# Two-layer adaptive-norm transformer with four mixers and top-2 routed experts

A Trainium2 kernel in raw Bass, and a series of changes to it. Each change is traced through the code, then its result is given.

Each engine runs its own instruction stream, and named semaphores with counted waits order the streams. The sync engine streams weight pieces into the slots of `ring`, the Tensor engine multiplies into eight PSUM banks, and the Vector and Scalar engines copy results out. In each norm but the last the Tensor engine transposes `xn` into banks 4 to 7, and Vector and Scalar scale the chunks into `hT`, each from its own banks. After routing, a loop of `rounds` trips gathers up to 128 tokens for one expert into banks 4 and 5, fills `xsT` from them, runs the expert, and scatters `ys` through banks 0 to 3 into `yacc`. The one-hot tables `sel01` and `selg` are rewritten by Vector each round.

## The inputs

The reference program's inputs, by name, type and shape:

~~~text
x: float32 [1, 256, 1024]
c: float32 [1, 1024]
w_ada: float32 [2, 1024, 6144]
b_ada: float32 [2, 6144]
g_mix: float32 [2, 1024]
w_in: float32 [2, 1024, 3656]
g_heads: float32 [2, 16, 64]
w_out: float32 [2, 1024, 1024]
g_ffn: float32 [2, 1024]
w_ff_gate: float32 [1, 1024, 2816]
w_ff_up: float32 [1, 1024, 2816]
w_ff_down: float32 [1, 2816, 1024]
w_router: float32 [1, 1024, 8]
w_exp_gate: float32 [1, 8, 1024, 3584]
w_exp_up: float32 [1, 8, 1024, 3584]
w_exp_down: float32 [1, 8, 3584, 1024]
g_final: float32 [1024]
~~~

## The kernel

This version passes the check below. Parts that the changes do not touch are left out, as marked.

~~~python
from contextlib import ExitStack
import numpy as np
import concourse.bass as bass
from concourse import mybir
F32 = mybir.dt.float32
I32 = mybir.dt.int32
U32 = mybir.dt.uint32
ALU = mybir.AluOpType
ACT = mybir.ActivationFunctionType
AX_X = mybir.AxisListType.X
P = 128
T = 256
D = 1024
KC = D // P
DEPTH = 2
HD = 64
NH = 4
MIX = 4
QKV = 3 * NH * HD
IH = 8
DSA_K = T // 4
FF = 2816
NE = 8
FE = 3584
EXTRA = 3
NR_MAX = NE + EXTRA
EPS = 1e-6
CW = 512
SLOTS = 7
FJ = -(-FF // CW)
EJ = FE // CW
BIG = 1e30
ARENA = 8800
TAKEN = -3e38
SQ = P + T
ALIBI = 12
C_IDENT, C_TRIU, C_NEGTRI, C_NEGONES, C_ONES, C_SLOT = (i * P for i in range(6))
C_STICK = 6 * P
C_CAUSAL = C_STICK + SQ
C_IOTA = C_CAUSAL + SQ
C_DESC = C_IOTA + NE
C_END = C_DESC + NE
ADA = 6 * D // CW
GATES = (4, 5, 10, 11)
# ... lines 45 to 64 left out
STREAM = stream()
ROUND = [x for j in range(EJ + 2) for x in
         ([("g", j), ("u", j)] if j < EJ else []) + ([("d", j - 2)] if j >= 2 else [])]
PLACE = {key: (i % SLOTS, i // SLOTS) for i, key in enumerate(STREAM)}
BASE = len(STREAM)
PER = len(ROUND) // SLOTS
assert len(ROUND) % SLOTS == 0
RPLACE = {key: ((BASE + i) % SLOTS, (BASE + i) // SLOTS) for i, key in enumerate(ROUND)}
def ada_after(l, at):
    i = STREAM.index(at) + 1
    out = []
    while i < len(STREAM) and STREAM[i][0] == "ada":
        out.append(STREAM[i])
        i += 1
    return out
ADA_ORDER = [k for k in STREAM if k[0] == "ada"]
ADA_NO = {k: n for n, k in enumerate(ADA_ORDER)}
# ... lines 82 to 107 left out
def build(nc, x, c, w_ada, b_ada, g_mix, w_in, g_heads, w_out, g_ffn, w_ff_gate, w_ff_up, w_ff_down,
          w_router, w_exp_gate, w_exp_up, w_exp_down, g_final, ctab_in, btab_in, out):
    with ExitStack() as ctx:
        def sb(name, shape, dt=F32):
            return ctx.enter_context(nc.sbuf_tensor(name, shape, dt))
        def sem(name):
            return ctx.enter_context(nc.semaphore(name))
# ... lines 115 to 133 left out
        def part(n):
            At.at += n
            assert At.at <= ARENA
            return arena[:, At.at - n:At.at]
# ... lines 138 to 163 left out
        ys = part(D)
        yacc = part(2 * D).rearrange("p (b n) -> p b n", b=2)
        sel01 = part(T).rearrange("p (b n) -> p b n", b=2)
        selg = part(T).rearrange("p (b n) -> p b n", b=2)
# ... lines 168 to 182 left out
        nxf = part(4)
        wr = part(KC * NE).rearrange("p (c e) -> p c e", c=KC)
        route_i = sb("route_i", [P, 4], I32)
        gfin = bt[:, 0:3, :].rearrange("p a n -> p (a n)")[:, 0:D]
        bank = [ctx.enter_context(nc.psum_tensor(f"bank{i}", [P, CW], F32)) for i in range(8)]
        full = [sem(f"full{i}") for i in range(SLOTS)]
        s_const, s_tab, s_x, s_rows = sem("const_in"), sem("tables_in"), sem("x_in"), sem("rows_in")
        s_wr, s_gfin, s_out = sem("router_in"), sem("gfinal_in"), sem("out_done")
        setup_t, setup_c = sem("setup_transposed"), sem("setup_copied")
        cond_r = sem("cond_ready")
        acc_r, ada_p, ada_c = sem("ada_sums"), sem("ada_product"), sem("ada_copied")
        ss_r, sq_r, xn_r = sem("square_sums"), sem("root"), sem("xn_ready")
        tr_p, tr_v, tr_a = sem("transposed"), sem("transposed_copied_v"), sem("transposed_copied_a")
        proj_p, proj_c = sem("projected"), sem("projected_copied")
        is_p, is_a, is_v = sem("index_scores"), sem("index_relu"), sem("index_sum")
        z_p, z_v, sp_r = sem("stick_scores"), sem("stick_scores_copied"), sem("stick_softplus")
        ze_a = sem("stick_exp_ln")
        suf_p, stT_v, stA_a = sem("stick_suffix"), sem("stick_log_weights"), sem("stick_weights")
        s_p, n_v, e_a = sem("scores"), sem("biased_scores"), sem("exponentials")
        pt_p, pt_c = sem("weights_transposed"), sem("weights_copied")
        o_p, o_v = sem("mixer_output"), sem("mixer_output_copied")
        hr_v, hq_a, on_v = sem("head_square_sums"), sem("head_roots"), sem("heads_normed")
        wo_p, x_v = sem("mixed"), sem("x_updated")
        gu_p, sg_a, h_v, y_p = sem("gate_up"), sem("silu"), sem("hidden"), sem("ffn_out")
        r_p, r_v, r_a, route_v = sem("router_product"), sem("router_step"), sem("router_exp"), sem("routed")
        sel_v, gat_p, xsT_v, xsT_a = sem("one_hots"), sem("gathered"), sem("gathered_v"), sem("gathered_a")
        sgt_p, sgt_v = sem("scatter_transposed"), sem("scatter_matrix")
        egu_p, esg_a, eh_v = sem("expert_gate_up"), sem("expert_silu"), sem("expert_hidden")
        et_p, et_a, ey_p = sem("expert_hidden_t"), sem("expert_hidden_t_copied"), sem("expert_out")
        ys_a, sct_p, yacc_v = sem("expert_out_copied"), sem("scattered"), sem("y_summed")
        dv, fin_a, fin_v = sem("vector_chain"), sem("final_act"), sem("final_ready")
        ident = ct[:, C_IDENT:C_IDENT + P]
        ones = ct[:, C_ONES:C_ONES + P]
        def slot(key, n, place=PLACE):
            return ring[:, place[key][0], 0:KC * n].rearrange("p (c n) -> p c n", c=KC)
        def slot_rows(key, nr, place=PLACE):
            return ring[:, place[key][0], 0:nr * D].rearrange("p (c n) -> p c n", c=nr)
        def arrived(eng, key):
            s, u = PLACE[key]
            eng.wait_ge(full[s], 16 * (u + 1))
        def released(key):
            kind, l, i = key
            return {"ada": (acc_r, ADA_NO.get(key, 0) + 1), "idxq": (proj_p, 25 * l + 4), "idxkw": (proj_p, 25 * l + 5),
                    "qk": (proj_p, 25 * l + 9 + 5 * i), "v": (proj_p, 25 * l + 10 + 5 * i),
                    "wout": (wo_p, 4 * l + 2 * i + 2), "ffg": (gu_p, min(4 * i + 4, FF // P)),
                    "ffu": (gu_p, min(4 * i + 4, FF // P)), "ffd": (y_p, i + 1)}[kind]
        def norm_no(l, which):
            return 3 * l + which
        def ff_tiles(j):
            return (min(FF, (j + 1) * CW) - j * CW) // P
        block = ctx.enter_context(nc.Block())
        @block.sync
        def _(sp):
# ... lines 236 to 256 left out
            def load(key):
                s, u = PLACE[key]
                n = STREAM.index(key)
                if n >= SLOTS:
                    sp.wait_ge(*released(STREAM[n - SLOTS]))
                src, dst = source(key)
                sp.dma_start(dst, src).then_inc(full[s], 16)
            sp.dma_start(rows[0:96, :], b_ada.rearrange("l (j p) -> (l j) p", p=P)).then_inc(s_rows, 16)
            sp.dma_start(rows[96:112, :], g_mix.rearrange("l (j p) -> (l j) p", p=P)).then_inc(s_rows, 16)
            sp.dma_start(rows[112:128, :], g_ffn.rearrange("l (j p) -> (l j) p", p=P)).then_inc(s_rows, 16)
            sp.dma_start(rows2[0:16, :], g_heads.rearrange("l (j a) d -> (l j) (a d)", a=2)).then_inc(s_rows, 16)
            sp.dma_start(rows2[16:24, :], c.rearrange("a (j p) -> (a j) p", p=P)).then_inc(s_rows, 16)
            sp.dma_start(ct[:, :], ctab_in).then_inc(s_const, 16)
            sp.dma_start(xs[:, :, :], x[0].rearrange("(b p) n -> p b n", p=P)).then_inc(s_x, 16)
            for n, key in enumerate(STREAM):
# ... lines 272 to 274 left out
            def load_piece(r, expert, i, before):
# ... lines 276 to 283 left out
                if what == "d":
                    src = w_exp_down[0, bass.ds(expert, 1), j * CW:(j + 1) * CW, :]
                    dst = slot_rows((what, j), 4, RPLACE)
                else:
                    src = (w_exp_gate if what == "g" else w_exp_up)[0, bass.ds(expert, 1), :, j * CW:(j + 1) * CW]
                    dst = slot((what, j), CW, RPLACE)
                sp.dma_start(dst, src.rearrange("e (c p) n -> p (e c) n", p=P)).then_inc(full[s], 16)
            for i in range(SLOTS):
                load_piece(0, 0, i, True)
            with sp.Fori(0, NE - 1) as r:
                for i in range(SLOTS, len(ROUND)):
                    load_piece(r, r, i, False)
                for i in range(SLOTS):
                    load_piece(r + 1, r + 1, i, False)
            for i in range(SLOTS, len(ROUND)):
                load_piece(NE - 1, NE - 1, i, False)
            sp.wait_ge(n_v, DEPTH * ALIBI)
            sp.dma_start(gfin, g_final.rearrange("(a n) -> a n", a=1).to_broadcast([P, D])).then_inc(s_gfin, 16)
            sp.wait_ge(route_v, 1)
            rounds = sp.value_load(route_i[0:1, 3:4], min_val=NE, max_val=NR_MAX)
            with sp.If(rounds > NE):
                with sp.Fori(NE, rounds) as r:
                    expert = sp.value_load(route_i[0:1, bass.ds(r - NE, 1)], min_val=0, max_val=NE - 1)
                    for i in range(len(ROUND)):
                        load_piece(r, expert, i, False)
            sp.wait_ge(fin_v, 1)
            sp.dma_start(out[0].rearrange("(b p) n -> p b n", p=P), xn[:, :, :]).then_inc(s_out, 16)
            sp.wait_ge(s_out, 16)
        @block.tensor
        def _(pe):
            mm = nc.tensor.matmul
            def ada(key):
                n = ADA_NO[key]
                _, l, i = key
                pe.wait_ge(acc_r, n + 1)
                if n:
                    pe.wait_ge(ada_c, n)
                a = acc[:, :]
                if i in GATES:
                    mm(bank[2][:, :], ones, a, start=True, stop=True)
                    for t in range(4):
                        row = l * 48 + 4 * i + t
                        last = mm(bank[2][:, t * P:(t + 1) * P], ident[:, row:row + 1].to_broadcast([P, P]), rows[:, :],
                                  start=False, stop=True, skip_group_check=True)
                else:
                    for t in range(4):
                        last = mm(bank[2][:, t:t + 1], a[:, t * P:(t + 1) * P], ones[:, 0:1], start=True, stop=True)
                last.then_inc(ada_p, 1)
            def turn(no):
                if no % 3 == 1:
                    pe.wait_ge(on_v, no // 3 + 1)
                else:
                    pe.wait_ge(xn_r, 2 * (no // 3) + (no % 3 == 2) + 1)
                for g in range(4):
                    for cc in range(2):
                        for b in range(2):
                            ch = 2 * g + cc
                            last = nc.tensor.transpose(bank[4 + g][:, cc * T + b * P:cc * T + (b + 1) * P],
                                                       xn[:, b, ch * P:(ch + 1) * P], ident)
                    last.then_inc(tr_p, 1)
            def turned(no):
                pe.wait_ge(tr_v, 4 * (no + 1))
                pe.wait_ge(tr_a, 4 * (no + 1))
            def group(G):
                if G >= 2:
                    pe.wait_ge(proj_c, G - 1)
                return bank[G % 2]
# ... lines 351 to 356 left out
            for l in range(DEPTH):
                def tiles(key, g0, n, w_cols):
                    arrived(pe, key)
                    w = slot(key, w_cols)
                    for t in range(n):
                        G = 25 * l + g0 + t
                        o = group(G)
                        for k in range(KC):
                            last = mm(o[:, 0:T], w[:, k, t * P:(t + 1) * P], hT[:, k, :],
                                      start=(k == 0), stop=(k == KC - 1))
                        last.then_inc(proj_p, 1)
# ... lines 368 to 383 left out
                def project(m):
# ... lines 385 to 389 left out
                    for b in range(2):
                        for k in range(KC):
                            last = mm(o[:, b * T:(b + 1) * T], hT[:, k, b * P:(b + 1) * P], w[:, k, :],
                                      start=(k == 0), stop=(k == KC - 1))
                    last.then_inc(proj_p, 1)
                    for k in ada_after(l, key):
                        ada(k)
                def half(h):
                    return slice(HD * (h % 2), HD * (h % 2) + HD)
                def values(m):
                    return vAB[:, m] if m < 2 else vCD[:, m - 2]
                project(0)
                pe.wait_ge(proj_c, 25 * l + 5)
                for h in range(IH):
                    if h >= 4:
                        pe.wait_ge(is_a, IH * l + h - 3)
                    o = bank[4 + h % 4]
                    mm(o[:, 0:P], iq[half(h), h // 2, 0:P], ik[half(h), 0:P], start=True, stop=True)
                    mm(o[:, P:SQ], iq[half(h), h // 2, P:T], ik[half(h), :], start=True, stop=True).then_inc(is_p, 1)
                project(1)
                for h in range(NH):
                    pe.wait_ge(is_a, IH * l + 5 + h)
                    pe.wait_ge(proj_c, 25 * l + 9)
                    q, k = qkT[half(h), 0, h // 2, :], qkT[half(h), 0, 2 + h // 2, :]
                    mm(bank[4 + h][:, 0:T], k[:, 0:P], q, start=True, stop=True)
                    mm(bank[4 + h][:, T:SQ], k[:, P:T], q[:, P:T], start=True, stop=True).then_inc(z_p, 1)
                project(2)
                for h in range(NH):
                    pe.wait_ge(sp_r, NH * l + h + 1)
                    o = bank[4 + h]
                    mm(o[:, 0:T], ct[:, C_NEGTRI:C_NEGTRI + P], eb[:, h, 0:T], start=True, stop=True)
                    mm(o[:, P:T], ct[:, C_NEGONES:C_NEGONES + P], eb[:, h, T:SQ], start=False, stop=True,
                       skip_group_check=True)
                    mm(o[:, T:SQ], ct[:, C_NEGTRI:C_NEGTRI + P], eb[:, h, T:SQ], start=True, stop=True).then_inc(suf_p, 1)
                def pv(m, h, wt, o):
                    v = values(m)
                    mm(o[:, h * HD:(h + 1) * HD], wt[:, 0:P], v[:, 0, h * HD:(h + 1) * HD], start=True, stop=True)
                    dst = o[:, T + h * HD:T + (h + 1) * HD]
                    mm(dst, wt[:, P:T], v[:, 0, h * HD:(h + 1) * HD], start=True, stop=False)
                    return mm(dst, wt[:, T:SQ], v[:, 1, h * HD:(h + 1) * HD], start=False, stop=True)
                def out_bank(m):
                    if 4 * l + m:
                        pe.wait_ge(o_v, 4 * l + m)
# ... lines 433 to 438 left out
                def score(n):
                    m, h = 1 + n // NH, n % NH
                    N = ALIBI * l + n
                    pe.wait_ge(proj_c, 25 * l + 9 + 5 * m)
                    if n >= 2:
                        pe.wait_ge(n_v, N - 1)
                    else:
                        pe.wait_ge(stT_v, NH * (l + 1))
                    o = bank[4 + n % 2]
                    q, k = qkT[half(h), m % 2, h // 2, :], qkT[half(h), m % 2, 2 + h // 2, :]
                    mm(o[:, 0:P], q[:, 0:P], k[:, 0:P], start=True, stop=True)
                    mm(o[:, P:SQ], q[:, P:T], k, start=True, stop=True).then_inc(s_p, 1)
                def turn_weights(n):
                    N = ALIBI * l + n
                    pe.wait_ge(e_a, N + 1)
                    if n >= 2:
                        pe.wait_ge(pt_c, N - 1)
                    for t in range(3):
                        last = nc.tensor.transpose(bank[6 + n % 2][:, t * P:(t + 1) * P],
                                                   ex[:, n % 2, t * P:(t + 1) * P], ident)
                    last.then_inc(pt_p, 1)
                def apply(n):
                    m, h = 1 + n // NH, n % NH
                    pe.wait_ge(pt_c, ALIBI * l + n + 1)
                    if h == 0:
                        out_bank(m)
                    pv(m, h, pt[:, n % 2, :], bank[3]).then_inc(o_p, 1)
                def softmax_heads(n0, n1):
                    for n in range(n0, n1 + 2):
                        if n < n1:
                            score(n)
                        if n0 <= n - 1 < n1:
                            turn_weights(n - 1)
                        if n - 2 >= n0:
                            apply(n - 2)
# ... lines 474 to 521 left out
            for b in range(2):
                for k in range(KC):
                    last = mm(bank[0][:, b * NE:(b + 1) * NE], hT[:, k, b * P:(b + 1) * P], wr[:, k, :],
                              start=(k == 0), stop=(k == KC - 1))
            last.then_inc(r_p, 1)
            pe.wait_ge(sel_v, 1)
            mm(bank[1][:, 0:NE], ct[:, C_TRIU:C_TRIU + P], chosen[:, 0, :], start=True, stop=True)
            mm(bank[1][:, NE:2 * NE], ones, chosen[:, 0, :], start=True, stop=False)
            mm(bank[1][:, NE:2 * NE], ct[:, C_TRIU:C_TRIU + P], chosen[:, 1, :], start=False, stop=True)
            mm(bank[1][:, 2 * NE:3 * NE], ones, chosen[:, 0, :], start=True, stop=False)
            mm(bank[1][:, 2 * NE:3 * NE], ones, chosen[:, 1, :], start=False, stop=True).then_inc(r_p, 1)
            pe.wait_ge(route_v, 1)
            rounds = pe.value_load(route_i[0:1, 3:4], min_val=NE, max_val=NR_MAX)
            with pe.Fori(0, rounds) as r:
                pe.wait_ge(sel_v, r + 2)
                for k in range(KC):
                    for b in range(2):
                        last = mm(bank[4 + k // 4][:, (k % 4) * P:(k % 4 + 1) * P], xn[:, b, k * P:(k + 1) * P],
                                  sel01[:, b, :], start=(b == 0), stop=(b == 1))
                last.then_inc(gat_p, 1)
                for b in range(2):
                    last = nc.tensor.transpose(bank[6][:, b * P:(b + 1) * P], selg[:, b, :], ident)
                last.then_inc(sgt_p, 1)
                pe.wait_ge(xsT_v, 4 * r + 4)
                pe.wait_ge(xsT_a, 4 * r + 4)
                for j in range(EJ + 2):
                    if j < EJ:
                        if j == 0:
                            pe.wait_ge(yacc_v, 4 * r + 1)
                        if j >= 2:
                            pe.wait_ge(eh_v, EJ * r + j - 1)
                        for a, what in enumerate("gu"):
                            s, u = RPLACE[what, j]
                            pe.wait_ge(full[s], r * (16 * PER) + 16 * (u + 1))
                            w = slot((what, j), CW, RPLACE)
                            for k in range(KC):
                                last = mm(bank[2 * (j % 2) + a][:, :], xsT[:, k, :], w[:, k, :],
                                          start=(k == 0), stop=(k == KC - 1))
                        last.then_inc(egu_p, 1)
                    if 1 <= j <= EJ:
# ... lines 562 to 581 left out
                for b in range(2):
                    for hf in range(2):
                        last = mm(bank[2 * hf + b][:, :], selgT[:, b * P:(b + 1) * P], ys[:, hf * CW:(hf + 1) * CW],
                                  start=True, stop=True)
                last.then_inc(sct_p, 1)
        @block.vector
        def _(ve):
            ts, tt, stt = nc.vector.tensor_scalar, nc.vector.tensor_tensor, nc.vector.scalar_tensor_tensor
            ttr = nc.vector.tensor_tensor_reduce
            count = {}
            def signal(ins, s):
                ins.then_inc(s, 1)
                count[s.name] = count.get(s.name, 0) + 1
            def own(s):
                ve.wait_ge(s, count[s.name])
            def then(ins):
                signal(ins, dv)
                own(dv)
            def ada_sum(key):
# ... lines 601 to 606 left out
                then(ts(acc[:, :], w[:, 0, :], cond[:, 0:1], None, ALU.mult))
                for k in range(1, KC):
                    ins = stt(acc[:, :], w[:, k, :], cond[:, k:k + 1], acc[:, :], ALU.mult, ALU.add)
                    if k < KC - 1:
                        then(ins)
                    else:
                        signal(ins, acc_r)
            def ada_take(key):
                _, l, i = key
                ve.wait_ge(ada_p, ADA_NO[key] + 1)
                if i in GATES:
                    if l:
                        own(x_v)
                    dst = gates[:, GATES.index(i) // 2, (i % 2) * CW:(i % 2 + 1) * CW]
                    signal(nc.vector.tensor_copy(dst, bank[2][:, :]), ada_c)
                    return
                part = mcol[:, l, 4 * i:4 * i + 4]
                ins = tt(part, bank[2][:, 0:4], cols[:, l * 48 + 4 * i:l * 48 + 4 * i + 4], ALU.add)
                if i // 2 in (1, 4):
                    then(ins)
                    w = i // 2 // 4
                    g0 = 96 + 16 * w + 8 * l + 4 * (i % 2)
                    ins = stt(acol[:, l, w, 4 * (i % 2):4 * (i % 2) + 4], part, 1.0, cols[:, g0:g0 + 4],
                              ALU.add, ALU.mult)
                signal(ins, ada_c)
            def ada(keys):
                for key in keys:
                    ada_sum(key)
                    ada_take(key)
            def norm(no):
                ve.wait_ge(sq_r, no + 1)
                then(nc.vector.reciprocal(st[:, 4:6], st[:, 2:4]))
                ts(xn[:, 0, :], xs[:, 0, :], st[:, 4:5], None, ALU.mult)
                signal(ts(xn[:, 1, :], xs[:, 1, :], st[:, 5:6], None, ALU.mult), xn_r)
            def turned(no):
                l, which = no // 3, no % 3
                if which != 1:
                    own(ada_c)
                for k in (0, 1, 4, 5):
                    g = k // 2
                    ve.wait_ge(tr_p, 4 * no + g + 1)
                    src = bank[4 + g][:, (k % 2) * T:(k % 2 + 1) * T]
                    if which == 1:
                        ins = ts(hT[:, k, :], src, cols[:, 128 + 8 * l + k:129 + 8 * l + k], None, ALU.mult)
                    else:
                        w = which // 2
                        ins = ts(hT[:, k, :], src, acol[:, l, w, k:k + 1],
                                 mcol[:, l, 24 * w + k:24 * w + k + 1], ALU.mult, ALU.add)
                    signal(ins, tr_v)
            def add_to_x(kind, hf, b, n):
                tmp = zb.rearrange("p h n -> p (h n)")[:, (n % 2) * CW:(n % 2 + 1) * CW]
                own(ada_c)
                if x_v.name in count:
                    own(x_v)
                then(tt(tmp, bank[4 + 2 * hf + b][:, :], gates[:, kind, hf * CW:(hf + 1) * CW], ALU.mult))
                part = xs[:, b, hf * CW:(hf + 1) * CW]
                signal(tt(part, part, tmp, ALU.add), x_v)
            nc.vector.memset(epst[:, 0:1], EPS)
            signal(nc.vector.memset(epst[:, 1:2], 1.0), dv)
            ve.wait_ge(setup_t, 1)
            signal(nc.vector.tensor_copy(cols[:, :], bank[4][:, 0:P + 24]), setup_c)
            own(setup_c)
            ada([("ada", 0, i) for i in range(4)])
            def heads(l, n0, n1):
                for n in range(n0, n1 + 2):
                    if n < n1:
                        N = ALIBI * l + n
# ... lines 674 to 683 left out
                        ttr(dst[:, 0:P], s[:, 0:P], bt[:, n, 0:P], 1.0, 3e38, ALU.add, ALU.min, mn[:, 0, n:n + 1])
                        signal(ttr(dst[:, P:SQ], s[:, P:SQ], bt[:, n, P:SQ], 1.0, 3e38, ALU.add, ALU.min,
                                   mn[:, 1, n:n + 1]), n_v)
                    if n0 <= n - 1 < n1:
                        N = ALIBI * l + n - 1
# ... lines 689 to 768 left out
            ve.wait_ge(r_p, 1)
            then(nc.vector.tensor_copy(lg, bank[0][:, 0:2 * NE].rearrange("p (b e) -> p b e", b=2)))
            for b in range(2):
                then(nc.vector.max(top[:, b, :], lg[:, b, :]))
                then(nc.vector.max_index(topi[:, b, :], top[:, b, :], lg[:, b, :]))
            then(nc.vector.tensor_copy(topf, topi[:, :, :]))
            for b in range(2):
                for k in range(2):
                    then(ts(oh[:, b, k, :], ct[:, C_IOTA:C_IOTA + NE], topf[:, b, k:k + 1], None, ALU.is_equal))
            signal(tt(chosen, oh[:, :, 0, :], oh[:, :, 1, :], ALU.add), sel_v)
            signal(tt(gt[:, :, 0], top[:, :, 1], top[:, :, 0], ALU.subtract), r_v)
            ve.wait_ge(r_a, 1)
            then(ts(gt[:, :, 2], gt[:, :, 1], 1.0, None, ALU.add))
            then(nc.vector.reciprocal(gt[:, :, 2], gt[:, :, 2]))
            then(tt(gt[:, :, 3], gt[:, :, 1], gt[:, :, 2], ALU.mult))
            own(sel_v)
            for b in range(2):
                then(ts(gate[:, b, 0:NE], oh[:, b, 0, :], gt[:, b, 2:3], None, ALU.mult))
                then(stt(gate[:, b, 0:NE], oh[:, b, 1, :], gt[:, b, 3:4], gate[:, b, 0:NE], ALU.mult, ALU.add))
            ve.wait_ge(r_p, 2)
            then(tt(pos[:, :, 0:NE], bank[1][:, 0:2 * NE].rearrange("p (b e) -> p b e", b=2), chosen, ALU.mult))
            then(ts(over, bank[1][:, 2 * NE:3 * NE], float(P), None, ALU.is_gt))
            then(tt(key, over, ct[:, C_DESC:C_DESC + NE], ALU.mult))
            then(nc.vector.max(key8, key))
            for r in range(EXTRA):
                then(ts(roh[:, r, :], key, key8[:, r:r + 1], None, ALU.is_equal))
                for b in range(2):
                    for table, first in ((pos, -float(P)), (gate, 0.0)):
                        then(ttr(scr, table[:, b, 0:NE], roh[:, r, :], 1.0, first, ALU.mult, ALU.add,
                                 table[:, b, NE + r:NE + r + 1]))
            then(ts(nxf[:, 0:EXTRA], key8[:, 0:EXTRA], -1.0, float(NE), ALU.mult, ALU.add))
            then(ts(nxf[:, 0:EXTRA], nxf[:, 0:EXTRA], float(NE - 1), None, ALU.min))
            then(nc.vector.tensor_reduce(nxf[:, 3:4], over, AX_X, ALU.add))
            then(ts(nxf[:, 3:4], nxf[:, 3:4], float(NE), None, ALU.add))
            signal(nc.vector.memset(yacc, 0.0), yacc_v)
            signal(nc.vector.tensor_copy(route_i[:, :], nxf), route_v)
            own(route_v)
            rounds = ve.value_load(route_i[0:1, 3:4], min_val=NE, max_val=NR_MAX)
            with ve.Fori(0, rounds) as r:
                for b in range(2):
                    p_ = pos[:, b, bass.ds(r, 1)]
                    ts(sel01[:, b, :], ct[:, C_SLOT:C_SLOT + P], p_, None, ALU.is_equal)
                    last = ts(selg[:, b, :], ct[:, C_SLOT:C_SLOT + P], p_, gate[:, b, bass.ds(r, 1)],
                              ALU.is_equal, ALU.mult)
                last.then_inc(sel_v, 1)
                ve.wait_ge(gat_p, r + 1)
                for k in range(KC // 2):
                    ts(xsT[:, k, :], bank[4 + k // 4][:, (k % 4) * P:(k % 4 + 1) * P], acol[:, 1, 1, k:k + 1],
                       mcol[:, 1, 24 + k:25 + k], ALU.mult, ALU.add).then_inc(xsT_v, 1)
                ve.wait_ge(sgt_p, r + 1)
                nc.vector.tensor_copy(selgT, bank[6][:, 0:T]).then_inc(sgt_v, 1)
                for j in range(EJ):
                    ve.wait_ge(esg_a, EJ * r + j + 1)
                    if j >= 2:
                        ve.wait_ge(et_p, EJ * r + j - 1)
                    tt(hs[:, j % 2, :], sg[:, j % 2, :], bank[2 * (j % 2) + 1][:, :], ALU.mult).then_inc(eh_v, 1)
                ve.wait_ge(sct_p, r + 1)
                ve.wait_ge(yacc_v, 4 * r + 1)
                for b in range(2):
                    for hf in range(2):
                        y_ = yacc[:, b, hf * CW:(hf + 1) * CW]
                        tt(y_, y_, bank[2 * hf + b][:, :], ALU.add).then_inc(yacc_v, 1)
            ve.wait_ge(yacc_v, rounds * 4 + 1)
            for b in range(2):
                then(tt(yacc[:, b, :], yacc[:, b, :], gates[:, 1, :], ALU.mult))
                signal(tt(xs[:, b, :], xs[:, b, :], yacc[:, b, :], ALU.add), x_v)
            own(x_v)
            ve.wait_ge(sq_r, 5)
            then(nc.vector.reciprocal(st[:, 4:6], st[:, 2:4]))
            ve.wait_ge(s_gfin, 16)
            stt(xn[:, 0, :], xs[:, 0, :], st[:, 4:5], gfin, ALU.mult, ALU.mult)
            stt(xn[:, 1, :], xs[:, 1, :], st[:, 5:6], gfin, ALU.mult, ALU.mult).then_inc(fin_v, 1)
        @block.scalar
        def _(ae):
            act = nc.scalar.activation
            eps, one = epst[:, 0:1], epst[:, 1:2]
            def norm(no, x_ready):
                x_ready()
                act(xn[:, 0, :], xs[:, 0, :], ACT.Square, accum_out=st[:, 0:1])
                act(xn[:, 1, :], xs[:, 1, :], ACT.Square, accum_out=st[:, 1:2]).then_inc(ss_r, 1)
                ae.wait_ge(ss_r, no + 1)
                act(st[:, 2:4], st[:, 0:2], ACT.Sqrt, bias=eps, scale=1.0 / D).then_inc(sq_r, 1)
            def turned(no, scales):
                l, which = no // 3, no % 3
                ae.wait_ge(ada_c, scales)
                for k in (2, 3, 6, 7):
                    g = k // 2
                    ae.wait_ge(tr_p, 4 * no + g + 1)
                    src = bank[4 + g][:, (k % 2) * T:(k % 2 + 1) * T]
                    if which == 1:
                        ins = act(hT[:, k, :], src, ACT.Copy, scale=cols[:, 128 + 8 * l + k:129 + 8 * l + k])
                    else:
                        w = which // 2
                        ins = act(hT[:, k, :], src, ACT.Identity, scale=acol[:, l, w, k:k + 1],
                                  bias=mcol[:, l, 24 * w + k:24 * w + k + 1])
                    ins.then_inc(tr_a, 1)
            def copied(G, dst, src, scale=1.0):
                ae.wait_ge(proj_p, G + 1)
                act(dst, src, ACT.Copy, scale=scale).then_inc(proj_c, 1)
            def qk(l, m, tiles):
                for t in tiles:
                    G = 25 * l + 5 + 5 * m + t
                    copied(G, qkT[:, m % 2, t, :], bank[G % 2][:, 0:T], 1.0 if t >= 2 else (-0.125 if m else 0.125))
            def v(l, m):
                G = 25 * l + 9 + 5 * m
                dst = vAB[:, m] if m < 2 else vCD[:, m - 2]
                copied(G, dst, bank[G % 2][:, :].rearrange("p (b n) -> p b n", b=2))
            def exps(l, n0, n1):
                for n in range(n0, n1):
                    N = ALIBI * l + n
                    ae.wait_ge(n_v, N + 1)
                    if n >= 2:
                        ae.wait_ge(pt_p, N - 1)
                    act(ex[:, n % 2, 0:P], nb[:, n % 2, 0:P], ACT.Exp, bias=mn[:, 0, n:n + 1], scale=-1.0,
                        accum_out=den[:, 0, n:n + 1])
                    act(ex[:, n % 2, P:SQ], nb[:, n % 2, P:SQ], ACT.Exp, bias=mn[:, 1, n:n + 1], scale=-1.0,
                        accum_out=den[:, 1, n:n + 1]).then_inc(e_a, 1)
            ae.wait_ge(setup_c, 1)
            act(cond[:, :], cols[:, 144:152], ACT.Silu).then_inc(cond_r, 1)
            for l in range(DEPTH):
                norm(2 * l, (lambda: ae.wait_ge(x_v, 8)) if l else (lambda: ae.wait_ge(s_x, 16)))
                turned(norm_no(l, 0), 22 if l else 4)
                for t in range(4):
                    G = 25 * l + t
                    copied(G, iq[:, t, :], bank[G % 2][:, 0:T])
                G = 25 * l + 4
# ... lines 895 to 908 left out
                ae.wait_ge(z_v, NH * (l + 1))
                act(eb[:, :, :], zb[:, :, :], ACT.Abs).then_inc(ze_a, 1)
                ae.wait_ge(ze_a, 3 * l + 1)
                act(eb[:, :, :], eb[:, :, :], ACT.Exp, scale=-1.0).then_inc(ze_a, 1)
                ae.wait_ge(ze_a, 3 * l + 2)
                act(eb[:, :, :], eb[:, :, :], ACT.Ln, bias=one).then_inc(ze_a, 1)
                qk(l, 2, range(3, 4))
                v(l, 2)
# ... lines 917 to 933 left out
                        if n >= 2:
                            ae.wait_ge(h_v, n - 1)
                        act(fsg[:, n % 2, :], bank[n % 2][:, 0:T], ACT.Silu).then_inc(sg_a, 1)
            ae.wait_ge(r_v, 1)
            act(gt[:, :, 1], gt[:, :, 0], ACT.Exp).then_inc(r_a, 1)
            ae.wait_ge(route_v, 1)
            rounds = ae.value_load(route_i[0:1, 3:4], min_val=NE, max_val=NR_MAX)
            with ae.Fori(0, rounds) as r:
                ae.wait_ge(gat_p, r + 1)
                for k in range(KC // 2, KC):
                    act(xsT[:, k, :], bank[4 + k // 4][:, (k % 4) * P:(k % 4 + 1) * P], ACT.Identity,
                        scale=acol[:, 1, 1, k:k + 1], bias=mcol[:, 1, 24 + k:25 + k]).then_inc(xsT_a, 1)
                for j in range(EJ + 1):
                    if j < EJ:
                        ae.wait_ge(egu_p, EJ * r + j + 1)
                        if j >= 2:
                            ae.wait_ge(eh_v, EJ * r + j - 1)
                        act(sg[:, j % 2, :], bank[2 * (j % 2)][:, :], ACT.Silu).then_inc(esg_a, 1)
                    if j:
                        ae.wait_ge(et_p, EJ * r + j)
                        if j >= 3:
                            ae.wait_ge(ey_p, EJ * r + j - 2)
                        act(hsT[:, (j - 1) % 2, :, :], bank[4 + (j - 1) % 2][:, :].rearrange("p (t n) -> p t n", t=4),
                            ACT.Copy).then_inc(et_a, 1)
                ae.wait_ge(ey_p, EJ * r + EJ)
                act(ys[:, 0:CW], bank[6][:, :], ACT.Copy)
                act(ys[:, CW:D], bank[7][:, :], ACT.Copy).then_inc(ys_a, 1)
            norm(4, lambda: ae.wait_ge(x_v, 14))
def kernel(**inputs):
    import concourse.bacc as bacc
    from concourse.bass_utils import run_bass_kernel_spmd
    names = ["x", "c", "w_ada", "b_ada", "g_mix", "w_in", "g_heads", "w_out", "g_ffn", "w_ff_gate", "w_ff_up",
             "w_ff_down", "w_router", "w_exp_gate", "w_exp_up", "w_exp_down", "g_final"]
    nc = bacc.Bacc("TRN2", target_bir_lowering=False, num_devices=1)
    arrays = {f"in_{n}": np.ascontiguousarray(inputs[n]) for n in names}
    arrays["ctab"], arrays["btab"] = constants()
    args = [nc.dram_tensor(n, a.shape, F32, kind="ExternalInput").ap() for n, a in arrays.items()]
    args.append(nc.dram_tensor("out", (1, T, D), F32, kind="ExternalOutput").ap())
# ... lines 972 to 975 left out
~~~

## The check

Each version is built for the chip and then run in the instruction-level simulator with its race detector on. The run must end, and the outputs must be finite and agree with the reference within bounds. A version can fail by a data race (a PSUM bank conflict among them), a semaphore race, a deadlock, NaN or inf, wrong values, a read of memory that it has not written, or a refusal by the build. The simulator fills memory that was never written with NaN and refuses most reads of bytes that still belong to an earlier tile.

## Change 1, to the kernel above

~~~diff
--- before.py
+++ after.py
@@ -805,6 +805,8 @@
             own(route_v)
             rounds = ve.value_load(route_i[0:1, 3:4], min_val=NE, max_val=NR_MAX)
             with ve.Fori(0, rounds) as r:
+                ve.wait_ge(gat_p, r)
+                ve.wait_ge(sgt_p, r)
                 for b in range(2):
                     p_ = pos[:, b, bass.ds(r, 1)]
                     ts(sel01[:, b, :], ct[:, C_SLOT:C_SLOT + P], p_, None, ALU.is_equal)
@@ -812,7 +814,7 @@
                               ALU.is_equal, ALU.mult)
                 last.then_inc(sel_v, 1)
                 ve.wait_ge(gat_p, r + 1)
-                for k in range(KC // 2):
+                for k in range(0, KC, 2):
                     ts(xsT[:, k, :], bank[4 + k // 4][:, (k % 4) * P:(k % 4 + 1) * P], acol[:, 1, 1, k:k + 1],
                        mcol[:, 1, 24 + k:25 + k], ALU.mult, ALU.add).then_inc(xsT_v, 1)
                 ve.wait_ge(sgt_p, r + 1)
~~~

The change makes the Vector engine fill the even chunks of `xsT` instead of the lower half, and adds waits on `gat_p` and `sgt_p` at the top of its round. Two things are to be checked: whether the new waits can always be met and cover the last reads of `sel01` and `selg`, and whether the Vector and Scalar loops together write each `xsT` chunk exactly once.

In each round PE raises `gat_p` once, on the last gather matmul over `sel01`, and `sgt_p` once, on the second transpose of `selg`. At the top of round r Vector asks for r of each. In round r - 1 it had already waited for r of each, so both new waits are met at once, and they cover the last reads of the two tables.

With `KC` at 8, `for k in range(0, KC, 2):` writes chunks 0, 2, 4 and 6, while Scalar keeps `for k in range(KC // 2, KC):`, chunks 4 to 7. Chunks 4 and 6 are written twice, and 1 and 3 never.

`bank[4 + k // 4]` puts chunks 4 to 7 in bank 5. Vector reads that bank for k = 4 and 6, Scalar for all four. Each starts on `gat_p` at r + 1 with no wait on the other, so nothing orders these reads, and a PSUM bank admits one engine per quadrant at a time, reads included. Scalar's first activation already reads bank 5, before PE can use a missing chunk, so the race there comes first.

Verdict: it fails with a data race.

Result: the version failed with a data race.

~~~text
PsumBankConflict: PSUM bank conflict (core 0): Activation READ(bank5) and the earlier DVE READ(bank5) both use PSUM bank 5, partitions 0-31, and nothing orders them: the earlier instruction is DVE instruction #645 and engine Activation is only synchronized with DVE instructions through #641. Two engines may not access one 2048-byte PSUM bank within the same 32-partition quadrant at the same time, reads included and whether or not their bytes overlap (here partitions 0-127 on DVE and 0-127 on Activation): the bank is one single-ported RAM per partition and the hardware does not arbitrate. On trn2 the NEFF runs to completion and NRT reports TRAINIUM_NC_ERROR_TYPE_PSUM_COLLISION (NRT_EXEC_COMPLETED_WITH_ERR, code 1004), a colliding read can return corrupted data and a colliding Activation or DVE write is mostly dropped; measured for every pairing of a PE write, an Activation read or write and a DVE read or write in one block, clean across quadrants and across banks. Order the two with a semaphore wait, or put them on different banks. (neuron-cc's scheduler fences such pairs, in a pass concourse does not run; Tile serializes the accesses to each PSUM bank.)
[cut]
~~~

## Change 2, to the kernel above

~~~diff
--- before.py
+++ after.py
@@ -197,6 +197,7 @@
         is_p, is_a, is_v = sem("index_scores"), sem("index_relu"), sem("index_sum")
         z_p, z_v, sp_r = sem("stick_scores"), sem("stick_scores_copied"), sem("stick_softplus")
         ze_a = sem("stick_exp_ln")
+        za_v = sem("stick_abs")
         suf_p, stT_v, stA_a = sem("stick_suffix"), sem("stick_log_weights"), sem("stick_weights")
         s_p, n_v, e_a = sem("scores"), sem("biased_scores"), sem("exponentials")
         pt_p, pt_c = sem("weights_transposed"), sem("weights_copied")
@@ -547,7 +548,7 @@
                 for j in range(EJ + 2):
                     if j < EJ:
                         if j == 0:
-                            pe.wait_ge(yacc_v, 4 * r + 1)
+                            pe.wait_ge(yacc_v, 4 * r)
                         if j >= 2:
                             pe.wait_ge(eh_v, EJ * r + j - 1)
                         for a, what in enumerate("gu"):
@@ -800,11 +801,13 @@
             then(ts(nxf[:, 0:EXTRA], nxf[:, 0:EXTRA], float(NE - 1), None, ALU.min))
             then(nc.vector.tensor_reduce(nxf[:, 3:4], over, AX_X, ALU.add))
             then(ts(nxf[:, 3:4], nxf[:, 3:4], float(NE), None, ALU.add))
-            signal(nc.vector.memset(yacc, 0.0), yacc_v)
+            then(nc.vector.memset(yacc, 0.0))
             signal(nc.vector.tensor_copy(route_i[:, :], nxf), route_v)
             own(route_v)
             rounds = ve.value_load(route_i[0:1, 3:4], min_val=NE, max_val=NR_MAX)
             with ve.Fori(0, rounds) as r:
+                ve.wait_ge(gat_p, r)
+                ve.wait_ge(sgt_p, r)
                 for b in range(2):
                     p_ = pos[:, b, bass.ds(r, 1)]
                     ts(sel01[:, b, :], ct[:, C_SLOT:C_SLOT + P], p_, None, ALU.is_equal)
@@ -823,12 +826,12 @@
                         ve.wait_ge(et_p, EJ * r + j - 1)
                     tt(hs[:, j % 2, :], sg[:, j % 2, :], bank[2 * (j % 2) + 1][:, :], ALU.mult).then_inc(eh_v, 1)
                 ve.wait_ge(sct_p, r + 1)
-                ve.wait_ge(yacc_v, 4 * r + 1)
+                ve.wait_ge(yacc_v, 4 * r)
                 for b in range(2):
                     for hf in range(2):
                         y_ = yacc[:, b, hf * CW:(hf + 1) * CW]
                         tt(y_, y_, bank[2 * hf + b][:, :], ALU.add).then_inc(yacc_v, 1)
-            ve.wait_ge(yacc_v, rounds * 4 + 1)
+            ve.wait_ge(yacc_v, rounds * 4)
             for b in range(2):
                 then(tt(yacc[:, b, :], yacc[:, b, :], gates[:, 1, :], ALU.mult))
                 signal(tt(xs[:, b, :], xs[:, b, :], yacc[:, b, :], ALU.add), x_v)
@@ -956,6 +959,7 @@
                         act(hsT[:, (j - 1) % 2, :, :], bank[4 + (j - 1) % 2][:, :].rearrange("p (t n) -> p t n", t=4),
                             ACT.Copy).then_inc(et_a, 1)
                 ae.wait_ge(ey_p, EJ * r + EJ)
+                ae.wait_ge(sct_p, r)
                 act(ys[:, 0:CW], bank[6][:, :], ACT.Copy)
                 act(ys[:, CW:D], bank[7][:, :], ACT.Copy).then_inc(ys_a, 1)
             norm(4, lambda: ae.wait_ge(x_v, 14))
~~~

The change moves the `yacc` memset from `yacc_v` to `dv`, lowers the `yacc_v` thresholds by one, adds waits on `gat_p`, `sgt_p` and `sct_p`, and declares `za_v`. Two things are to be checked: whether every `yacc_v` wait still orders the `yacc` updates and the reuse of banks 0 to 3, and whether the added waits protect `sel01`, `selg` and `ys` without a circular wait.

Four adds per round each read one of banks 0 to 3, update one quarter of `yacc` and raise `yacc_v` by one. With the memset on `dv`, `4 * r` means that all adds of rounds 0 to r - 1 are done. PE needs that before it overwrites the banks, and Vector before it updates `yacc` again. In round 0 the threshold is 0: `then` has made Vector wait for the memset, and PE has passed `route_v` at 1, signalled after the memset that the old threshold counted and after the routing reads of banks 0 and 1. `rounds * 4` covers the last adds.

Vector waits for `gat_p` and `sgt_p` at r + 1 inside each round, so the next round's top waits are already met. They count the readers of `sel01` and `selg`. On PE, round r - 1's scatter of `ys` precedes round r's gather, and the Trainium skill's page "TensorE: Matmul & The Clock Gate" has matmuls complete in program order. Scalar's `gat_p` wait at r + 1 therefore implies `sct_p` at r. Each added wait looks back one round, so no circle closes, and nothing uses `za_v`.

Verdict: it passes the check.

Result: the version passed the check.

## Change 3, to the kernel above

~~~diff
--- before.py
+++ after.py
@@ -324,7 +324,7 @@
                     for t in range(4):
                         row = l * 48 + 4 * i + t
                         last = mm(bank[2][:, t * P:(t + 1) * P], ident[:, row:row + 1].to_broadcast([P, P]), rows[:, :],
-                                  start=False, stop=True, skip_group_check=True)
+                                  start=False, stop=(t == 3), skip_group_check=True)
                 else:
                     for t in range(4):
                         last = mm(bank[2][:, t:t + 1], a[:, t * P:(t + 1) * P], ones[:, 0:1], start=True, stop=True)
~~~

The change sets `stop` only on the last of the four bias matmuls that `ada` adds into `bank[2]` for the gate columns. Two things are to be checked: whether every column of `bank[2]` belongs to a closed accumulation group when `ada_take` copies it, and whether each bias matmul still adds to the `ones` product in its own columns.

`mm(bank[2][:, :], ones, a, start=True, stop=True)` opens and closes a group over all 512 columns in one instruction. The four bias matmuls carry `start=False` and `skip_group_check=True`, so none of them begins a group. With `stop` False for t = 0, 1 and 2, the columns stay as the first matmul left them, closed. `ada_take` waits for `ada_p`, which the t = 3 matmul raises, and matmuls complete in program order, so the copy of `bank[2][:, :]` follows all five.

The first matmul writes 128 partitions by 512 fp32 columns, the whole 2 KiB bank, and leaves every written-bit set. The bias matmuls write `t * P:(t + 1) * P`: columns 0 to 127, 128 to 255, 256 to 383 and 384 to 511. Each column is met once with its bit set, so the bias is added to the `ones` product. The Trainium skill's page "PSUM — Partial Sum Buffer" states that the last-matmul flag has no observable effect and the bits stay set. The sums are the same for either value of `stop`.

Verdict: it passes the check.

Result: the version passed the check.
